# A change to a kernel

A Trainium2 kernel in Tile. Each change is traced through the code before it is run; then its result is given, and at the end why.

## The inputs

From the reference program:

~~~python
D_MODEL = 1024
BATCH = 1
SEQ = 1024
DEPTH = 1
A_HEADS = 8
A_HEAD_DIM = 64
A_WIDTH = A_HEADS * A_HEAD_DIM
IDX_HEADS = 8
IDX_DIM = 32
INDEX_TOPK = 256
SPARSE_Q_BLOCK = 64
N_BUCKETS = 32
MAX_DISTANCE = 128
B_HEADS = 4
B_KEY_DIM = 64
B_VAL_DIM = 128
B_KEY_WIDTH = B_HEADS * B_KEY_DIM
B_WIDTH = B_HEADS * B_VAL_DIM
GATE_RANK = 16
GATE_TEMP = 16.0
GLA_CHUNK = 64
MIX_WIDTH = A_WIDTH + B_WIDTH
PROJ_SPLITS = (A_WIDTH, A_WIDTH, A_WIDTH,
               IDX_HEADS * IDX_DIM, IDX_DIM, IDX_HEADS,
               B_KEY_WIDTH, B_KEY_WIDTH, B_WIDTH,
               GATE_RANK, B_WIDTH)
PROJ_WIDTH = 3 * A_WIDTH + IDX_HEADS * IDX_DIM + IDX_DIM + IDX_HEADS + 2 * B_KEY_WIDTH + B_WIDTH + GATE_RANK + B_WIDTH
N_GROUPS = 4
EXPERTS_PER_GROUP = 8
N_EXPERTS = N_GROUPS * EXPERTS_PER_GROUP
EXPERT_TOPK = 2
D_EXPERT = 256
EPS = 1e-6
kernel_name = "hymba_dsa_gla_hier_moe_layer"
_drawn_inputs = setup_inputs
def setup_inputs(seed: int = 0) -> dict:
    key = jax.random.key(seed)
    ks = jax.random.split(key, 20)
    f32 = jnp.float32
    nrm = lambda k, shape, scale: jax.random.normal(k, shape, f32) * scale
    return {
        "x": nrm(ks[0], (BATCH, SEQ, D_MODEL), 1.0),
        "norm1_g": 1.0 + nrm(ks[1], (DEPTH, D_MODEL), 0.01),
        "w_in": nrm(ks[2], (DEPTH, D_MODEL, PROJ_WIDTH), D_MODEL ** -0.5),
        "q_norm_g": 1.0 + nrm(ks[3], (DEPTH, A_HEAD_DIM), 0.01),
        "k_norm_g": 1.0 + nrm(ks[4], (DEPTH, A_HEAD_DIM), 0.01),
        "rel_bias": nrm(ks[5], (N_BUCKETS, A_HEADS), 0.5),
        "gla_gate_w2": nrm(ks[6], (DEPTH, GATE_RANK, B_KEY_WIDTH), GATE_RANK ** -0.5),
        "gla_gate_b": nrm(ks[7], (DEPTH, B_KEY_WIDTH), 0.1),
        "gla_out_norm_g": 1.0 + nrm(ks[8], (DEPTH, B_VAL_DIM), 0.01),
        "w_out": nrm(ks[9], (DEPTH, MIX_WIDTH, D_MODEL), MIX_WIDTH ** -0.5),
        "norm2_g": 1.0 + nrm(ks[10], (DEPTH, D_MODEL), 0.01),
        "w_router_group": nrm(ks[11], (DEPTH, D_MODEL, N_GROUPS), D_MODEL ** -0.5),
        "b_router_group": nrm(ks[12], (DEPTH, N_GROUPS), 0.01),
        "w_router_expert": nrm(ks[13], (DEPTH, D_MODEL, N_EXPERTS), D_MODEL ** -0.5),
        "b_router_expert": nrm(ks[14], (DEPTH, N_EXPERTS), 0.01),
        "w_exp_gate": nrm(ks[15], (DEPTH, N_EXPERTS, D_MODEL, D_EXPERT), D_MODEL ** -0.5),
        "w_exp_up": nrm(ks[16], (DEPTH, N_EXPERTS, D_MODEL, D_EXPERT), D_MODEL ** -0.5),
        "w_exp_down": nrm(ks[17], (DEPTH, N_EXPERTS, D_EXPERT, D_MODEL), D_EXPERT ** -0.5),
    }
def setup_inputs(seed=0):
    import zlib
    import numpy as np
    out = dict(_drawn_inputs(seed))
    spreads = {}
    factors = {'norm1_g': 2.768,
     'q_norm_g': 8.0,
     'k_norm_g': 8.0,
     'gla_out_norm_g': 4.208,
     'norm2_g': 3.089,
     'b_router_group': 4.868,
     'b_router_expert': 4.497}
    for name, (base, spread) in spreads.items():
        noise = np.random.default_rng([zlib.crc32(name.encode()), seed]).standard_normal(out[name].shape)
        drawn = base * np.exp(spread * noise) if base else spread * noise
        out[name] = __import__('jax').numpy.asarray(drawn.astype(out[name].dtype))
    for name, factor in factors.items():
        out[name] = (out[name] * factor).astype(out[name].dtype)
    return out
~~~

## The kernel

This version passes the check below. Parts that the changes do not touch are left out, as marked.

~~~python
from contextlib import ExitStack
from statistics import NormalDist
import numpy as np
import concourse.bass as bass
import concourse.tile as tile
from concourse import mybir
from concourse._compat import with_exitstack
F32 = mybir.dt.float32
F32R = mybir.dt.float32r
F16 = mybir.dt.float16
BF = mybir.dt.bfloat16
I32 = mybir.dt.int32
U8 = mybir.dt.uint8
AF = mybir.ActivationFunctionType
OP = mybir.AluOpType
AX = mybir.AxisListType
PSUM = bass.MemoryType.PSUM
DRAM = bass.MemoryType.DRAM
P = 128
S = 1024
D = 1024
NT = S // P
KC = D // P
EPS = 1e-6
QA, KA, VA, IQ, GLR, QB, KB, VB, RG = 0, 512, 1024, 1536, 2856, 1832, 2088, 2344, 2872
TOPK = 256
TARGET = 252.0
NSEARCH = 7
NEG = -1e30
MARK = -3e38
OUTSIDE = -2e38
MARK_T = -2.5e38
CAP = 96
NE = 32
WBUFS = 10
LOG_FLOOR = -21.0 * 16.0
LEVELS = (64, 32, 16, 8)
BUCKET_START = [0, 1, 2, 3, 4, 5, 6, 7, 8, 9, 10, 11, 12, 13, 14, 15, 16, 19, 21, 24, 27, 31, 35, 40, 46, 52, 59,
                67, 77, 87, 99, 113]
CF_ZQ = 0
CF_CS = CF_ZQ + 6
CF_TOK = CF_CS + 6
CF_IOTA8 = CF_TOK + NT
CF_FILL = CF_IOTA8 + 8
CF_STEP = CF_FILL + NT
CF_IDENT = CF_STEP + 4
CF_N = CF_IDENT + P
CH_TRI = 0
CH_ONE = P
CH_IOTA = 2 * P
CH_N = CH_IOTA + NE
# ... lines 52 to 71 left out
    ch = np.zeros((P, CH_N), np.float32)
# ... lines 73 to 82 left out
def layer(ctx, tc, x, norm1_g, w_in, q_norm_g, k_norm_g, rel_bias, gla_gate_w2, gla_gate_b, gla_out_norm_g, w_out,
# ... lines 84 to 86 left out
    V, A, G, T = nc.vector, nc.scalar, nc.gpsimd, nc.tensor
    def dump(name, ap):
        if name in dbg:
            nc.sync.dma_start(dbg[name], ap)
    def f32(ap):
        return ap.bitcast(F32)
    A.preload_act_table_set("natural_log_exp_and_others")
    const = ctx.enter_context(tc.tile_pool(name="const", bufs=1, side="left"))
    p_psum = ExitStack()
    psum = p_psum.enter_context(tc.tile_pool(name="psum", bufs=2, space=PSUM))
    n_mm = 3
    dram = ctx.enter_context(tc.tile_pool(name="dram", bufs=1, space=DRAM))
    def ps_pj():
        return psum.tile([P, 512], F32, tag="pj", name="pj", bufs=2)
    def ps_tp():
        return psum.tile([P, 4, P], F32, tag="tp", name="tp", bufs=2)
    def ps_mm():
        return psum.tile([P, 512], F32, tag="mm", name="mm", bufs=n_mm)
    def rsqrt(pool, y, ss, scale, bias, n, eng=None):
        e = eng or V
        u = pool.tile([P, n], F32, name="rs_u", tag=f"rs_u{n}")
        w = pool.tile([P, n], F32, name="rs_w", tag=f"rs_w{n}")
        V.tensor_scalar(u, ss, scale, bias, op0=OP.mult, op1=OP.add)
        A.activation(w, u, AF.Ln)
        A.activation(w, w, AF.Exp, scale=-0.5)
        e.tensor_tensor(u, u, w, op=OP.mult)
        e.tensor_tensor(u, u, w, op=OP.mult)
        e.tensor_scalar(u, u, -0.5, 1.5, op0=OP.mult, op1=OP.add)
        e.tensor_tensor(y, w, u, op=OP.mult)
    cf = const.tile([P, CF_N], F32, name="cf")
    nc.sync.dma_start(cf, con[:, :CF_N])
    ident = cf[:, CF_IDENT:CF_IDENT + P]
    ch = const.tile([P, CH_N], F16, name="ch")
    gm = const.tile([P, 5, P], U8, name="gm")
    g1 = const.tile([P, KC], F32, name="g1")
    gvo = const.tile([P, 1], F32, name="gvo")
    gb = const.tile([P, 2], F32, name="gb")
    w2 = const.tile([16, 256], F32, name="w2")
    gqk = const.tile([P, 1], F32, name="gqk")
    gk_ = const.tile([P, 1], F32, name="gk_")
    rstd = const.tile([P, NT], F32, name="rstd")
    nrstd = const.tile([P, NT], F32, name="nrstd")
    ssq = const.tile([P, NT], F32, name="ssq")
    glr = const.tile([P, NT, 16], F32, name="glr")
    small = const
    h2d = dram.tile([S, D + NE], F32, name="h2d")
    skew = dram.tile([8, P, 384], F32, name="skew")
    mixd = [dram.tile([P, KC, P], F32, name=f"mixd{t}") for t in range(NT)]
    rtp = ctx.enter_context(tc.tile_pool(name="rtp", bufs=1, side="left"))
    sel = rtp.tile([P, NT, NE], F16, name="sel")
    gates_k = rtp.tile([P, NT, NE], F32, name="gates_k")
    p_mask = ExitStack()
    mkp = p_mask.enter_context(tc.tile_pool(name="mkp", bufs=1, side="left"))
    maskb = mkp.tile([P, NT * (NT + 1) // 2 * P], BF, name="maskb")
    def mask(t, a=0, b=None):
        o = t * (t + 1) // 2 * P
        return maskb[:, o + a:o + ((t + 1) * P if b is None else b)]
    p_h = ExitStack()
    hp = p_h.enter_context(tc.tile_pool(name="hp", bufs=NT, side="right"))
    wp = p_h.enter_context(tc.tile_pool(name="wp", bufs=WBUFS, side="right"))
    hT = []
    p2 = ExitStack()
    gqp = p2.enter_context(tc.tile_pool(name="gqp", bufs=10, side="right"))
    p1 = ExitStack()
    scp = p1.enter_context(tc.tile_pool(name="scp", bufs=1, side="left"))
    acc = {t: scp.tile([P, (t + 1) * P], F32, name=f"acc{t}") for t in range(2, NT)}
    p1b = ExitStack()
    w1p = p1b.enter_context(tc.tile_pool(name="w1p", bufs=1, side="right"))
    idp = p1b.enter_context(tc.tile_pool(name="idp", bufs=2, side="right"))
    def load_w(pieces, pool=None, width=384):
        wh, wl = [], []
        for kk in range(0, KC, 2):
            raw = wp.tile([P, 2, 384], F32, tag="wr", name="wr", bufs=3)[:, :, :width]
            o = 0
            for c, n in pieces:
                nc.sync.dma_start(raw[:, :, o:o + n],
                                  w_in[0, kk * P:(kk + 2) * P, c:c + n].rearrange("(k p) c -> p k c", p=P))
                o += n
            for k in range(2):
                a = (pool or wp).tile([P, width], F32R, tag=f"wh{kk + k}" if pool else "wh", name="wh")
                b = (pool or wp).tile([P, width], F32R, tag=f"wl{kk + k}" if pool else "wl", name="wl")
                A.activation(a, raw[:, k], AF.Copy)
                (V if pool else G).tensor_tensor(b, raw[:, k], f32(a), op=OP.subtract)
                wh.append(a)
                wl.append(b)
        return wh, wl
    def project(t, w, width=384):
        wh, wl = w
        ps = ps_pj()
        for k in range(KC):
            hh, hl = hT[t][:, 0, k], hT[t][:, 1, k]
            T.matmul(ps[:, :width], hh, wh[k], start=(k == 0), stop=False)
            T.matmul(ps[:, :width], hh, wl[k], start=False, stop=False)
            T.matmul(ps[:, :width], hl, wh[k], start=False, stop=(k == KC - 1))
        return ps
    def prepare(t):
        xt = idp.tile([P, D], F32, name="xt", tag="big", bufs=3)
        nc.sync.dma_start(xt, x[0, t * P:(t + 1) * P])
        hT.append(hp.tile([P, 2, KC, P], F32R, name="hT", tag="hT"))
        sq = idp.tile([P, D], BF, name="sq", tag="sq", bufs=1)
        xsc = idp.tile([P, KC, P], F32, name="xsc", tag="big", bufs=3)
        for hf in range(2):
            tp = ps_tp()
            for k in range(4):
                T.transpose(tp[:, k], xt[:, (hf * 4 + k) * P:(hf * 4 + k + 1) * P], ident)
            hi, lo = (hT[t][:, i, hf * 4:hf * 4 + 4] for i in range(2))
            xs = xsc[:, hf * 4:hf * 4 + 4]
            V.tensor_tensor(xs, tp, g1[:, hf * 4:hf * 4 + 4, None].to_broadcast([P, 4, P]), op=OP.mult)
            A.activation(hi, xs, AF.Copy)
            G.tensor_tensor(lo, xs, f32(hi), op=OP.subtract)
        c = slice(t, t + 1)
        A.activation(sq, xt, AF.Square, accum_out=ssq[:, c])
        rsqrt(idp, rstd[:, c], ssq[:, c], 1.0 / D, EPS, 1)
        V.tensor_scalar(nrstd[:, c], rstd[:, c], -1.0, None, op0=OP.mult)
    with nc.allow_non_contiguous_dma("small parameter"):
        nc.sync.dma_start(g1, norm1_g[0].rearrange("(k p) -> p k", p=P))
    prepare(0)
    w_idx = load_w([(IQ, 296), (GLR, 16)], w1p, 312)
    prepare(1)
    craw = idp.tile([P, CH_N + 5 * P], F32, name="craw", tag="big", bufs=3)
    nc.sync.dma_start(craw, con[:, CF_N:CF_N + CH_N + 5 * P])
    G.tensor_copy(ch, craw[:, :CH_N])
    G.tensor_copy(gm, craw[:, CH_N:].rearrange("p (l t) -> p l t", l=5))
# ... lines 210 to 217 left out
    k4T = w1p.tile([P, S], F32R, name="k4T")
    iww = w1p.tile([P, NT, 8], F32, name="iww")
    q4Ts = {}
    def index(t):
        pj = project(t, w_idx, 312)
        pr = idp.tile([P, 312], F32, name="pr", tag="pr")
        A.activation(pr, pj[:, :312], AF.Copy, scale=rstd[:, t:t + 1])
        V.tensor_scalar(iww[:, t], pr[:, 288:296], 0.0625, None, op0=OP.mult)
        k4 = idp.tile([P, 2, 2, 32], F32R, name="k4", tag="k4")
        ikb = pr[:, None, 256:288].to_broadcast([P, 2, 32])
        V.tensor_copy(k4[:, :, 0], ikb)
        V.tensor_tensor(k4[:, :, 1], ikb, f32(k4[:, :, 0]), op=OP.subtract)
        tp = ps_tp()
        T.transpose(tp[:, 0], f32(k4.rearrange("p a b d -> p (a b d)")), ident)
        A.activation(k4T[:, t * P:(t + 1) * P], tp[:, 0], AF.Copy)
        G.tensor_copy(glr[:, t], pr[:, 296:312])
        if t < 2:
            return
        q4 = idp.tile([P, 8, 2, 2, 32], F32R, name="q4", tag="q4", bufs=1)
        iqb = pr[:, 0:256].rearrange("p (h d) -> p h d", h=8)
        for j in range(2):
            V.tensor_copy(q4[:, :, 0, j], iqb)
        for j in range(2):
            G.tensor_tensor(q4[:, :, 1, j], iqb, f32(q4[:, :, 0, 0]), op=OP.subtract)
        q4T = idp.tile([P, 8, P], F32R, name="q4T", tag="q4T", bufs=2)
        for hf in range(2):
            tp = ps_tp()
            for h in range(4):
                T.transpose(tp[:, h], f32(q4[:, hf * 4 + h].rearrange("p a b d -> p (a b d)")), ident)
            A.activation(q4T[:, hf * 4:hf * 4 + 4], tp, AF.Copy)
        q4Ts[t] = q4T
    def scores(t):
        q4T = q4Ts[t]
        L = (t + 1) * P
        for h in range(8):
            rl = idp.tile([P, S], F32, name="rl", tag="big", bufs=3)
# ... lines 254 to 264 left out
    gq, gv = {}, {}
    def qkv_load(p):
        c = p * P
        return load_w([(QB + c, P), (KB + c, P), (VB + 2 * c, P)])
    def vr_load(p):
        c = p * P
        return load_w([(VB + 2 * c + P, P), (RG + 2 * c, 2 * P)])
    def project_qkv(p, t, w):
        pj = project(t, w)
        gq[p, t] = gqp.tile([P, 384], F32, name="gq", tag="gq", bufs=10)
        A.activation(gq[p, t], pj[:, :384], AF.Copy, scale=rstd[:, t:t + 1])
    def project_vr(p, t, w):
        pj = project(t, w)
        g = gvp.tile([P, 384], F32, name="gv", tag="gv", bufs=10)
        gv[p, t] = g
        A.activation(g[:, :P], pj[:, :P], AF.Copy, scale=rstd[:, t:t + 1])
        e = g[:, P:]
        A.activation(e, pj[:, P:384], AF.Exp, scale=nrstd[:, t:t + 1])
        A.activation(e, e, AF.Ln, bias=1.0)
        A.activation(e, e, AF.Exp, scale=-1.0)
        V.scalar_tensor_tensor(e, pj[:, P:384], rstd[:, t:t + 1], e, op0=OP.mult, op1=OP.mult)
    w = qkv_load(0)
    for t in range(2, NT):
        prepare(t)
    for t in range(NT):
# ... lines 290 to 294 left out
    bkt = w1p.tile([32, 384], F32, name="bkt")
    nc.sync.dma_start(bkt, con[:32, CF_N + CH_N + 5 * P:])
    rb = w1p.tile([32, 8], F32, name="rb")
    nc.sync.dma_start(rb, rel_bias)
    for h in range(8):
        rbb = idp.tile([32, P], F32, name="rbb", tag="rbb")
        V.tensor_scalar(rbb, rb[:, h:h + 1].to_broadcast([32, P]), -1.0, None, op0=OP.mult)
        ps = ps_pj()
        T.matmul(ps[:, :384], rbb, bkt, start=True, stop=True)
        sk = idp.tile([P, 384], F32, name="sk", tag="pr")
        A.activation(sk, ps[:, :384], AF.Copy)
        nc.sync.dma_start(skew[h], sk)
    p1b.close()
    gvp = p2.enter_context(tc.tile_pool(name="gvp", bufs=1, side="right"))
    glp = p2.enter_context(tc.tile_pool(name="glp", bufs=1, side="right"))
    srp = p1.enter_context(tc.tile_pool(name="srp", bufs=2, side="left"))
    st = {n: srp.tile([P, 6], F32, name="st_" + n, bufs=1) for n in
          "s1 s2 mean sd v c lo hi clo chi num den w tmp".split()}
    gei = srp.tile([P, 6], I32, name="gei", bufs=1)
    lti = srp.tile([P, 6], I32, name="lti", bufs=1)
    for t in range(2, NT):
        j = t - 2
        m = t * P
        jk = srp.tile([P, S], F32, name="jk", tag="jk")
        A.activation(jk[:, :m], acc[t][:, :m], AF.Copy, accum_out=st["s1"][:, j:j + 1])
        jk = srp.tile([P, S], F32, name="jk", tag="jk")
# ... lines 321 to 328 left out
    V.scalar_tensor_tensor(st["lo"], st["sd"], -5.0, st["mean"], op0=OP.mult, op1=OP.add)
    V.scalar_tensor_tensor(st["hi"], st["sd"], 5.0, st["mean"], op0=OP.mult, op1=OP.add)
# ... lines 331 to 335 left out
    def search(it):
        for t in range(2, NT):
            j = t - 2
            jk = srp.tile([P, S], F32, name="jk", tag="jk")
            V.tensor_scalar(jk[:, :(t + 1) * P], acc[t], st["v"][:, j:j + 1], None, op0=OP.is_ge, op1=OP.add,
                            accum_out=st["c"][:, j:j + 1])
        V.tensor_scalar(gei, st["c"], TARGET, None, op0=OP.is_ge)
        V.tensor_scalar(lti, st["c"], TARGET, None, op0=OP.is_lt)
        V.copy_predicated(st["lo"], gei, st["v"])
        V.copy_predicated(st["clo"], gei, st["c"])
        V.copy_predicated(st["hi"], lti, st["v"])
        V.copy_predicated(st["chi"], lti, st["c"])
        if it == NSEARCH - 1:
            return
        if it == 0:
            V.tensor_scalar(st["num"], st["c"], -TARGET, None, op0=OP.add)
            V.tensor_tensor(st["num"], st["num"], cf[:, CF_CS:CF_CS + 6], op=OP.mult)
            V.tensor_tensor(st["num"], st["num"], st["sd"], op=OP.mult)
            V.tensor_tensor(st["v"], st["v"], st["num"], op=OP.add)
            V.tensor_tensor(st["v"], st["v"], st["lo"], op=OP.max)
            V.tensor_tensor(st["v"], st["v"], st["hi"], op=OP.min)
        else:
            V.tensor_scalar(st["num"], st["clo"], -TARGET, None, op0=OP.add)
            V.tensor_tensor(st["den"], st["clo"], st["chi"], op=OP.subtract)
            V.reciprocal(st["den"], st["den"])
            V.tensor_tensor(st["num"], st["num"], st["den"], op=OP.mult)
            V.tensor_tensor(st["w"], st["hi"], st["lo"], op=OP.subtract)
            V.tensor_tensor(st["w"], st["w"], st["num"], op=OP.mult)
            V.tensor_tensor(st["v"], st["lo"], st["w"], op=OP.add)
    for it in range(NSEARCH):
        search(it)
    V.tensor_scalar(gei, st["clo"], float(TOPK), None, op0=OP.is_le)
    V.copy_predicated(st["hi"], gei, st["lo"])
    V.copy_predicated(st["chi"], gei, st["clo"])
    V.tensor_scalar(st["c"], st["chi"], -1.0, float(TOPK), op0=OP.mult, op1=OP.add)
    dump("need", st["c"])
    V.tensor_scalar(st["w"], st["c"], 8.0, None, op0=OP.is_gt)
    nbad = const.tile([P, 1], F32, name="nbad")
    V.tensor_reduce(nbad, st["w"], axis=AX.X, op=OP.add)
    zero = srp.tile([P, P], F32, name="zero", tag="zero", bufs=1)
    G.memset(zero, 0.0)
    for t in range(2):
        o = t * P
        if t:
            G.memset(mask(t, 0, P), 0.0)
        G.affine_select(mask(t, o, o + P), zero, pattern=[[-1, P]], compare_op=OP.is_ge, fill=-NEG, base=0,
                        channel_multiplier=1)
    def make_mask(t):
        j = t - 2
        L = (t + 1) * P
        m8 = srp.tile([P, 8], F32, name="m8", tag="m8")
        k8 = srp.tile([P, 8], F32, name="k8", tag="k8")
        kp = srp.tile([P, 8], I32, name="kp", tag="kp")
        b1 = srp.tile([P, S], F32, name="b1", tag="jk")
        V.tensor_scalar(b1[:, :L], acc[t], st["hi"][:, j:j + 1], MARK, op0=OP.is_ge, op1=OP.mult)
        V.tensor_tensor(b1[:, :L], b1[:, :L], acc[t], op=OP.add)
        V.max(m8, b1[:, :L])
        V.memset(k8, -MARK)
        V.tensor_scalar(kp, cf[:, CF_IOTA8:CF_IOTA8 + 8], st["c"][:, j:j + 1], None, op0=OP.is_lt)
        V.copy_predicated(k8, kp, m8)
        b2 = srp.tile([P, S], F32, name="b2", tag="jk")
        V.match_replace(b2[:, :L], k8, b1[:, :L], MARK)
        V.tensor_scalar(mask(t), b2[:, :L], MARK_T, -NEG, op0=OP.is_gt, op1=OP.mult)
    for t in range(2, NT):
        make_mask(t)
    st_s = [glp.tile([P, P], F32, name=f"st_s{p}") for p in range(2)]
    at = [glp.tile([P, 2, 2, P], F32, name=f"at{i}") for i in range(1)]
    for a in at:
        G.memset(a, 0.0)
    def halves(ap, h):
        v = ap.rearrange("p a t -> p (a t)").rearrange("p (n s) -> p n s", s=2 * h)
        return v[:, :, :h], v[:, :, h:]
    def by_head():
        return [ps_mm()[:, :2 * P].rearrange("p (i t) -> p i t", i=2) for _ in range(2)]
    def gla(p, u):
        ts = (2 * u, 2 * u + 1)
        tp = ps_tp()
        for i, t in enumerate(ts):
            T.transpose(tp[:, i], gq[p, t][:, 0:P], ident)
            T.transpose(tp[:, 2 + i], gq[p, t][:, P:2 * P], ident)
        qk = glp.tile([P, 4, P], F32, name="qk", tag="qk")
        A.activation(qk, tp, AF.Copy)
        qT, kTt = qk[:, 0:2], qk[:, 2:4]
        zp = ps_tp()
        for i, t in enumerate(ts):
            T.transpose(zp[:16, 2 + i], glr[:, t], ident)
        glT = glp.tile([16, 2, P], F32, name="glT", tag="glT")
# ... lines 423 to 425 left out
        zb = glp.tile([P, 2, P], F32, name="zb", tag="zb")
        l = glp.tile([P, 2, P], F32, name="l", tag="l")
        A.activation(zb, zp[:, 0:2], AF.Identity, bias=gb[:, p:p + 1])
        A.activation(l, zb, AF.Abs)
        A.activation(l, l, AF.Exp, scale=-1.0)
        A.activation(l, l, AF.Ln, bias=1.0)
        la, lc = zb, l
        V.scalar_tensor_tensor(la, zb, 0.0, l, op0=OP.min, op1=OP.subtract)
        V.tensor_scalar(lc, la, LOG_FLOOR, None, op0=OP.max)
        b = glp.tile([P, 2, P], F32, name="b", tag="b")
        bc = glp.tile([P, 2, P], F32, name="bc", tag="bc")
# ... lines 437 to 439 left out
        dd = glp.tile([P, 6, 2, P], F32, name="dd", tag="dd")
# ... lines 441 to 447 left out
        bcv = bc.rearrange("p a t -> p (a t)").rearrange("p (n s) -> p n s", s=8)
        ddv = dd[:, 5].rearrange("p a t -> p (a t)").rearrange("p (n s) -> p n s", s=8)
        G.tensor_tensor(ddv, bcv, bcv[:, :, 3:4].to_broadcast([P, 32, 8]), op=OP.subtract)
        en = glp.tile([P, 2, P], F32, name="en", tag="en")
        A.activation(en, dd[:, 5], AF.Exp, scale=-0.0625)
        A.activation(dd, dd, AF.Exp, scale=0.0625)
        eb = glp.tile([P, 2, P], F32, name="eb", tag="eb")
        A.activation(eb, b, AF.Exp, scale=0.0625)
        el = glp.tile([P, 2], F32, name="el", tag="el")
        V.tensor_copy(el, eb[:, :, P - 1])
        for i, h in enumerate(LEVELS):
            e0, e1 = halves(dd[:, i], h)
            V.tensor_tensor(e0, halves(kTt, h)[0], e0, op=OP.mult)
            V.tensor_tensor(e1, halves(qT, h)[1], e1, op=OP.mult)
        kd, qd, qc, kc = dd[:, 4], eb, dd[:, 5], en
        V.tensor_tensor(kd, kTt, kd, op=OP.mult)
        V.tensor_tensor(qd, qT, qd, op=OP.mult)
        V.tensor_tensor(qc, qT, qc, op=OP.mult)
        V.tensor_tensor(kc, kTt, kc, op=OP.mult)
        a = at[0]
        rows = (slice(0, 64), slice(64, 128))
# ... lines 469 to 480 left out
        kt = glp.tile([P, 2, P], F32, name="kt", tag="kt")
        A.activation(kt, tk[:, 0:2], AF.Copy)
        po = by_head()
# ... lines 484 to 498 left out
        ms = glp.tile([P, 4], F32, name="ms", tag="ms")
        sq = glp.tile([P, P], F32, name="gsq", tag="gsq")
        for i in range(2):
            for h in range(2):
                A.activation(sq, po[h][:, i], AF.Square, accum_out=ms[:, 2 * i + h:2 * i + h + 1])
        rsqrt(glp, ms, ms, 1.0 / P, 64 * EPS, 4)
        o = glp.tile([P, 2, 2, P], F32, name="o", tag="o")
        for i, t in enumerate(ts):
            for h in range(2):
                V.scalar_tensor_tensor(o[:, i, h], po[h][:, i], ms[:, 2 * i + h:2 * i + h + 1],
# ... lines 509 to 513 left out
        oT = glp.tile([P, 4, P], F32, name="oT", tag="oT")
        A.activation(oT, tp, AF.Copy)
        for i, t in enumerate(ts):
            nc.sync.dma_start(mixd[t][:, 4 + 2 * p:6 + 2 * p], oT[:, 2 * i:2 * i + 2])
    w = vr_load(0)
    for t in range(NT):
        project_vr(0, t, w)
    w = qkv_load(1)
    for u in range(4):
        gla(0, u)
        project_qkv(1, 2 * u, w)
        project_qkv(1, 2 * u + 1, w)
    w = vr_load(1)
    for t in range(4):
        project_vr(1, t, w)
    nb16 = const.tile([P, 1], F16, name="nb16")
    V.tensor_copy(nb16, nbad)
    pf = ps_pj()
    T.matmul(pf[0:1, 0:1], nb16, ch[:, CH_ONE:CH_ONE + 1], start=True, stop=True)
    flag = const.tile([1, 1], I32, name="flag")
    V.tensor_copy(flag, pf[0:1, 0:1])
    rv = nc.vector.value_load(flag[0:1, 0:1], min_val=0, max_val=6 * P)
    with tc.If(rv > 0):
        for t in range(2, NT):
            m8 = srp.tile([P, 8], F32, name="fm8", tag="m8")
# ... lines 539 to 544 left out
    ap1 = p_att.enter_context(tc.tile_pool(name="ap1", bufs=1, side="left"))
    kT = [ap1.tile([P, 2, S], F32R, name="kT0", tag="kT0"), None]
    va = [ap1.tile([P, NT, P], F32, name="va0", tag="va0"), None]
    def a_load(p):
        return load_w([(QA + p * P, P), (KA + p * P, P), (VA + p * P, P)])
    qparts = {}
    def evac_att(p, t, pj, pool, tag=None):
        qk = pool.tile([P, 4, 64], F32, name="aqk", tag="aqk")
        A.activation(qk.rearrange("p h d -> p (h d)"), pj[:, :256], AF.Copy, scale=rstd[:, t:t + 1])
        A.activation(va[p % 2][:, t], pj[:, 256:384], AF.Copy, scale=rstd[:, t:t + 1])
        sq = pool.tile([P, 4, 64], F32, name="asq", tag="asq")
        A.activation(sq, qk, AF.Square)
        sm = pool.tile([P, 4], F32, name="asm", tag="asm")
        V.tensor_reduce(sm, sq, axis=AX.X, op=OP.add)
        rsqrt(pool, sm, sm, 1.0 / 64, EPS, 4)
        qk2 = pool.tile([P, 4, 2, 64], F32, name="qk2", tag="qk2")
        V.tensor_tensor(qk2, qk[:, :, None, :].to_broadcast([P, 4, 2, 64]),
                        sm[:, :, None, None].to_broadcast([P, 4, 2, 64]), op=OP.mult)
        tp = psum.tile([P, 4, P], F32, tag="po", name="po", bufs=1) if tag else ps_tp()
        for h in range(4):
            T.transpose(tp[:, h], qk2[:, h].rearrange("p a d -> p (a d)"), ident)
        qp = ap1.tile([P, 2, 2, P], F32R, name="qp", tag="qp", bufs=9)
        qparts[p, t] = qp
        A.activation(qp[:, 0], tp[:, 0:2], AF.Copy, scale=gqk)
        V.scalar_tensor_tensor(qp[:, 1], tp[:, 0:2], gqk, f32(qp[:, 0]), op0=OP.mult, op1=OP.subtract)
        dst = kT[p % 2][:, :, t * P:(t + 1) * P]
        A.activation(dst, tp[:, 2:4], AF.Copy)
        V.tensor_tensor(dst[64:128], tp[64:128, 2:4], f32(dst[64:128]), op=OP.subtract)
    wa = a_load(0)
    for u in range(4):
        gla(1, u)
        if u < 2:
            project_vr(1, 2 * u + 4, w)
            project_vr(1, 2 * u + 5, w)
        else:
            for t in range(4 * u - 8, 4 * u - 4):
                evac_att(0, t, project(t, wa), ap1, "po")
    p2.close()
    ap2 = p_att.enter_context(tc.tile_pool(name="ap2", bufs=1, side="left"))
    kT[1] = ap2.tile([P, 2, S], F32R, name="kT1")
    va[1] = ap2.tile([P, NT, P], F32, name="va1")
    atp = p_att.enter_context(tc.tile_pool(name="atp", bufs=2, side="left"))
    bts = {}
    def load_bias(p):
        bts[p] = atp.tile([P, 2, 256], F32, name="bt", tag="bt")
        for i in range(2):
            src = bass.AP(tensor=skew.tensor, offset=skew.offset + (2 * p + i) * P * 384 + 127,
                          ap=[[383, P], [1, 256]])
            nc.sync.dma_start(bts[p][:, i], src)
    def attend(p, t, keep=None):
        L = (t + 1) * P
        near = min(L, 256)
        far = L - near
        qp = qparts[p, t]
        pts = []
        for i in range(2):
            cb = atp.tile([P, 256], F32, name="cb", tag="cb")
            G.tensor_tensor(cb[:, :near], bts[p][:, i, 256 - near:], mask(t, far, L), op=OP.add)
            z = atp.tile([P, S], F32, name="z", tag="z", bufs=3)
            mx = atp.tile([P, 4], F32, name="mx", tag="mx", bufs=4)
# ... lines 605 to 618 left out
            pt = atp.tile([P, NT, P], F32, name="pt", tag="pt", bufs=3)
# ... lines 620 to 629 left out
        po = psum.tile([P, 512], F32, tag="po", name="po", bufs=1)
# ... lines 631 to 637 left out
        oa = atp.tile([P, P], F32, name="oa", tag="oa")
# ... lines 639 to 650 left out
    psum = p_psum.enter_context(tc.tile_pool(name="psum2", bufs=2, space=PSUM))
    n_mm = 2
    p6 = ExitStack()
    wop = p6.enter_context(tc.tile_pool(name="wop", bufs=1, side="right"))
    woh = [wop.tile([P, D], F32R, name=f"woh{k}") for k in range(KC)]
    wol = [wop.tile([P, D], F32R, name=f"wol{k}") for k in range(KC)]
    mxp = p_att.enter_context(tc.tile_pool(name="mxp", bufs=2, side="left"))
    g2b = mxp.tile([P, D], F32, name="g2b", bufs=1)
    g2 = mxp.tile([P, KC], F32, name="g2", bufs=1)
    wr = mxp.tile([P, KC, 36], F32, name="wr", bufs=1)
    rbias = mxp.tile([P, 36], F32, name="rbias", bufs=1)
    for k in range(KC):
        wraw = mxp.tile([P, D], F32, name="wraw", tag="xt2", bufs=3)
# ... lines 664 to 679 left out
    lacc = rtp.tile([P, 8, 4, 2, 3], F32, name="lacc")
    count = rtp.tile([P, NE], F16, name="count")
    pos = rtp.tile([P, NT, NE], F32, name="pos")
    def extend_lists(t):
# ... lines 684 to 692 left out
        free = mxp.tile([P, NE], F32, name="free", tag="free", bufs=1)
        V.tensor_scalar(free, sel[:, t], -1.0, 1.0, op0=OP.mult, op1=OP.add)
        slot = mxp.tile([P, NE], F32, name="slot", tag="slot", bufs=1)
        V.scalar_tensor_tensor(slot, free, cf[:, CF_FILL + t:CF_FILL + t + 1], pos[:, t], op0=OP.mult, op1=OP.add)
        ge = mxp.tile([P, 4, NE], F16, name="lge", tag="lge", bufs=1)
        V.tensor_tensor(ge, slot[:, None, :].to_broadcast([P, 4, NE]),
                        cf[:, CF_STEP:CF_STEP + 4, None].to_broadcast([P, 4, NE]), op=OP.is_ge)
        low = mxp.tile([P, NE], F16, name="low", tag="low", bufs=1)
        V.scalar_tensor_tensor(slot, ge[:, 1], -32.0, slot, op0=OP.mult, op1=OP.add)
        V.scalar_tensor_tensor(slot, ge[:, 2], -32.0, slot, op0=OP.mult, op1=OP.add)
        V.tensor_scalar(low, slot, 1000.0, None, op0=OP.min)
        bb = mxp.tile([P, NE, 32], F16, name="bb", tag="bb", bufs=1)
# ... lines 705 to 707 left out
        aa = mxp.tile([P, 2, 3, NE], F16, name="aa", tag="aa", bufs=1)
# ... lines 709 to 720 left out
    def last_attend(t):
        xt = xts[t] = mxp.tile([P, D], F32, name="xt2", tag="xt2", bufs=3)
        nc.sync.dma_start(xt, x[0, t * P:(t + 1) * P])
        mt = mts[t] = mxp.tile([P, KC, P], F32, name="mt", tag="mt")
        nc.sync.dma_start(mt[:, 0:3], mixd[t][:, 0:3])
        nc.sync.dma_start(mt[:, 4:8], mixd[t][:, 4:8])
        attend(3, t, mt[:, 3])
    def project_out(t):
        mt, xt = mts[t], xts[t]
        mhl = (ap1 if t % 2 else mxp).tile([P, 2, KC, P], F32R, name="mhl", tag="kT0" if t % 2 else "mhl", bufs=1)
        mh, ml = mhl[:, 0], mhl[:, 1]
        A.activation(mh, mt, AF.Copy)
        V.tensor_tensor(ml, mt, f32(mh), op=OP.subtract)
# ... lines 734 to 741 left out
    def route(t):
        x2 = xts[t]
        h2T = ap1.tile([P, KC, P], F32, name="h2T", tag="va0")
        for hf in range(2):
# ... lines 746 to 752 left out
        pr = rts[t] = psum.tile([P, 512], F32, tag="rt", name="rt", bufs=1) if t < NT - 2 else ps_pj()
        for k in range(KC):
            T.matmul(pr[:, :36], h2T[:, k], wr[:, k], start=(k == 0), stop=(k == KC - 1))
        jk = ap1.tile([P, D], BF, name="jk2", tag="qk2")
        h2 = mxp.tile([P, D + NE], F32, name="h2", tag="h2", bufs=1)
        sm = mxp.tile([P, 16], F32, name="sm", tag="sm")
        A.activation(jk, x2, AF.Square, accum_out=sm[:, 0:1])
        rsqrt(mxp, sm[:, 0:1], sm[:, 0:1], 1.0 / D, EPS, 1)
        lg = mxp.tile([P, 40], F32, name="lg", tag="lg")
# ... lines 762 to 764 left out
        m8 = mxp.tile([P, 8], F32, name="gm8", tag="gm8")
# ... lines 766 to 768 left out
        mr = mxp.tile([P, 8], F32, name="mr", tag="mr")
        V.match_replace(mr, m8, lg[:, 0:8], MARK)
        V.tensor_scalar(mr, mr, MARK_T, NEG, op0=OP.is_gt, op1=OP.mult)
        eg = mxp.tile([P, 4], F32, name="eg", tag="eg")
        A.activation(eg, lg[:, 0:4], AF.Exp, bias=sm[:, 1:2], accum_out=sm[:, 2:3])
        em = mxp.tile([P, 4, 8], F32, name="em", tag="em")
# ... lines 775 to 777 left out
        k8 = mxp.tile([P, 8], F32, name="gk8", tag="gk8")
# ... lines 779 to 781 left out
        mr2 = mxp.tile([P, NE], F32, name="mr2", tag="mr2")
# ... lines 783 to 786 left out
        ex = mxp.tile([P, NE], F32, name="ex", tag="ex")
        A.activation(ex, emf, AF.Exp, bias=sm[:, 3:4])
# ... lines 789 to 805 left out
    ewps = [p7.enter_context(tc.tile_pool(name="ewp", bufs=3, side="right"))]
    slots = [0, 0, 0, 1]
    def load_expert(e, q=nc.sync):
        pool = ewps[slots[e % 4]]
        wgu = pool.tile([P, KC, 2, 256], F32, name="wgu", tag="wgu")
        wd = pool.tile([P, 2, D], F32, name="wd", tag="wd")
        q.dma_start(wgu[:, :, 0], w_exp_gate[0, e].rearrange("(k p) f -> p k f", p=P))
        q.dma_start(wgu[:, :, 1], w_exp_up[0, e].rearrange("(k p) f -> p k f", p=P))
        q.dma_start(wd, w_exp_down[0, e].rearrange("(c p) d -> p c d", p=P))
        return wgu, wd
# ... lines 816 to 822 left out
    psum = p_psum.enter_context(tc.tile_pool(name="psum3", bufs=2, space=PSUM))
# ... lines 824 to 826 left out
    ne = rtp.tile([P, NE], F32, name="ne")
# ... lines 828 to 833 left out
    mine = rtp.tile([P, NE], I32, name="mine")
    V.tensor_scalar(mine, ne, cf[:, CF_TOK:CF_TOK + 1], None, op0=OP.is_gt)
    idx = rtp.tile([P, NE], I32, name="idx")
# ... lines 837 to 840 left out
    over = rtp.tile([1, 1], F32, name="over")
    V.tensor_reduce(over, ne[0:1], axis=AX.X, op=OP.max)
    overi = rtp.tile([1, 1], I32, name="overi")
# ... lines 844 to 846 left out
    ewps.append(p7.enter_context(tc.tile_pool(name="ewq", bufs=1, side="right")))
    exp_ = p7.enter_context(tc.tile_pool(name="exp", bufs=2, side="left"))
    spl = p7.enter_context(tc.tile_pool(name="spl", bufs=14, side="left"))
    def split_weights(wgu, wd):
        units = [wgu[:, k].rearrange("p a f -> p (a f)") for k in range(KC)]
        units += [wd[:, c, h * 512:(h + 1) * 512] for c in range(2) for h in range(2)]
        parts = []
        for i, u in enumerate(units):
            hi = spl.tile([P, 512], F32R, name="ehi", tag="ehi")
            lo = spl.tile([P, 512], F32R, name="elo", tag="elo")
            A.activation(hi, u, AF.Copy)
            (G if i % 4 == 3 else V).tensor_tensor(lo, u, f32(hi), op=OP.subtract)
            parts.append((hi, lo))
        return parts
    def split_tokens(xg, n):
        xT = exp_.tile([P, 2, KC, n], F32R, name="xT", tag="xT")
        for hf in range(2):
            tp = ps_tp()
            for k in range(4):
                T.transpose(tp[:, k, :n], xg[:n, (hf * 4 + k) * P:(hf * 4 + k + 1) * P], ident[:n, :n])
            ks = slice(hf * 4, hf * 4 + 4)
            A.activation(xT[:, 0, ks], tp[:, :, :n], AF.Copy)
            V.tensor_tensor(xT[:, 1, ks], tp[:, :, :n], f32(xT[:, 0, ks]), op=OP.subtract)
        return xT
    def three(ps, x, y, first, last):
        T.matmul(ps, x[0], y[0], start=first, stop=False)
        T.matmul(ps, x[0], y[1], start=False, stop=False)
        T.matmul(ps, x[1], y[0], start=False, stop=last)
    def up(xT, parts, gate, n):
        pu = ps_pj()
        for k in range(KC):
            three(pu[:n], (xT[:, 0, k], xT[:, 1, k]), parts[k], k == 0, k == KC - 1)
        sl = exp_.tile([P, 256], F32, name="sl", tag="sl")
        A.activation(sl[:n], pu[:n, 0:256], AF.Silu)
        V.scalar_tensor_tensor(sl[:n], sl[:n], gate, pu[:n, 256:512], op0=OP.mult, op1=OP.mult)
        return sl
    def down(sl, parts, n, store):
# ... lines 884 to 886 left out
        hTt = exp_.tile([P, 2, 2, n], F32R, name="hTt", tag="hTt")
        A.activation(hTt[:, 0], tp[:, 0:2, :n], AF.Copy)
        V.tensor_tensor(hTt[:, 1], tp[:, 0:2, :n], f32(hTt[:, 0]), op=OP.subtract)
        y = exp_.tile([P, D], F32, name="y", tag="y")
        for hf in range(2):
# ... lines 892 to 899 left out
    def fetch(e):
        xg = exp_.tile([P, D + NE], F32, name="xg", tag="xg", bufs=3)
        G.indirect_dma_start(out=xg[:CAP], out_offset=None, in_=h2d[:],
                             in_offset=bass.IndirectOffsetOnAxis(ap=idx[:CAP, e:e + 1], axis=0))
        return xg
    def store_to(e):
        def store(y):
            G.indirect_dma_start(out=out[0], out_offset=bass.IndirectOffsetOnAxis(ap=idx[:CAP, e:e + 1], axis=0),
                                 in_=y[:CAP], in_offset=None, compute_op=OP.add)
        return store
# ... lines 910 to 925 left out
    god = dram.tile([NE, P, NT], F32, name="god")
    with tc.If(nov > CAP):
        gov = exp_.tile([P, NE, NT], F32, name="gov", bufs=1)
# ... lines 929 to 932 left out
        with tc.For_i(0, NE, 1) as e:
            wgu = ewps[0].tile([P, KC, 2, 256], F32, name="wgu", tag="wgu")
            nc.sync.dma_start(wgu[:, :, 0], w_exp_gate[0, bass.ds(e, 1)].rearrange("o (k p) f -> p (o k) f", p=P))
            nc.sync.dma_start(wgu[:, :, 1], w_exp_up[0, bass.ds(e, 1)].rearrange("o (k p) f -> p (o k) f", p=P))
            wd = ewps[0].tile([P, 2, D], F32, name="wd", tag="wd")
            nc.sync.dma_start(wd, w_exp_down[0, bass.ds(e, 1)].rearrange("o (c p) d -> p (o c) d", p=P))
            parts = split_weights(wgu, wd)
            ge = exp_.tile([P, NT], F32, name="ge", tag="ge")
            nc.sync.dma_start(ge, god[bass.ds(e, 1)].rearrange("o p t -> p (o t)"))
            for t in range(NT):
                xg = exp_.tile([P, D + NE], F32, name="xg", tag="xg", bufs=3)
                nc.sync.dma_start(xg[:, :D], h2d[t * P:(t + 1) * P, :D])
                def store(y, t=t):
                    G.dma_start(out[0, t * P:(t + 1) * P], y, accum_op=OP.add)
# ... lines 947 to 949 left out
def key_chunks(t):
    L = (t + 1) * P
    if L <= 512:
        return [(0, L)]
    first = 384 if L in (640, 896) else 512
    return [(0, first), (first, L - first)]
_INS = ['x', 'norm1_g', 'w_in', 'q_norm_g', 'k_norm_g', 'rel_bias', 'gla_gate_w2', 'gla_gate_b', 'gla_out_norm_g',
        'w_out', 'norm2_g', 'w_router_group', 'b_router_group', 'w_router_expert', 'b_router_expert', 'w_exp_gate',
        'w_exp_up', 'w_exp_down']
def kernel(**inputs):
# ... lines 960 to 964 left out
    for name, a in named:
        arrays[f"in_{name}_dram"] = a
        args.append(nc.dram_tensor(f"in_{name}_dram", a.shape, mybir.dt.from_np(a.dtype), kind="ExternalInput").ap())
    args.append(nc.dram_tensor("out_0_dram", (1, S, D), F32, kind="ExternalOutput").ap())
# ... lines 969 to 973 left out
~~~

## The check

Each version is built for the chip and then run in the instruction-level simulator with its race detector on. The run must end, and the outputs must be finite and agree with the reference within bounds. A version can fail by a data race, a semaphore race, a deadlock, NaN or inf, wrong values, a read of memory that it has not written, or a refusal by the build. The simulator fills memory that was never written with NaN and refuses most reads of bytes that still belong to an earlier tile. Tile gives a tile its slot at its first write; tiles of one tag take their slots in the order in which the code first writes them, while other ready work may be reordered; a deadlock over slots is found when the kernel is built.

## Change 1, to the kernel above

~~~diff
--- before.py
+++ after.py
@@ -32,7 +32,8 @@
 MARK_T = -2.5e38
 CAP = 96
 NE = 32
-WBUFS = 10
+WBUFS = 9
+GBUFS = 9
 LOG_FLOOR = -21.0 * 16.0
 LEVELS = (64, 32, 16, 8)
 BUCKET_START = [0, 1, 2, 3, 4, 5, 6, 7, 8, 9, 10, 11, 12, 13, 14, 15, 16, 19, 21, 24, 27, 31, 35, 40, 46, 52, 59,
@@ -193,7 +194,7 @@
             xs = xsc[:, hf * 4:hf * 4 + 4]
             V.tensor_tensor(xs, tp, g1[:, hf * 4:hf * 4 + 4, None].to_broadcast([P, 4, P]), op=OP.mult)
             A.activation(hi, xs, AF.Copy)
-            G.tensor_tensor(lo, xs, f32(hi), op=OP.subtract)
+            (G if hf else V).tensor_tensor(lo, xs, f32(hi), op=OP.subtract)
         c = slice(t, t + 1)
         A.activation(sq, xt, AF.Square, accum_out=ssq[:, c])
         rsqrt(idp, rstd[:, c], ssq[:, c], 1.0 / D, EPS, 1)
@@ -203,10 +204,6 @@
     prepare(0)
     w_idx = load_w([(IQ, 296), (GLR, 16)], w1p, 312)
     prepare(1)
-    craw = idp.tile([P, CH_N + 5 * P], F32, name="craw", tag="big", bufs=3)
-    nc.sync.dma_start(craw, con[:, CF_N:CF_N + CH_N + 5 * P])
-    G.tensor_copy(ch, craw[:, :CH_N])
-    G.tensor_copy(gm, craw[:, CH_N:].rearrange("p (l t) -> p l t", l=5))
     with nc.allow_non_contiguous_dma("small parameter"):
         nc.sync.dma_start(gvo, gla_out_norm_g.rearrange("o p -> p o"))
         nc.sync.dma_start(gb, gla_gate_b[0].rearrange("(k p) -> p k", p=P))
@@ -238,7 +235,7 @@
         for j in range(2):
             V.tensor_copy(q4[:, :, 0, j], iqb)
         for j in range(2):
-            G.tensor_tensor(q4[:, :, 1, j], iqb, f32(q4[:, :, 0, 0]), op=OP.subtract)
+            V.tensor_tensor(q4[:, :, 1, j], iqb, f32(q4[:, :, 0, 0]), op=OP.subtract)
         q4T = idp.tile([P, 8, P], F32R, name="q4T", tag="q4T", bufs=2)
         for hf in range(2):
             tp = ps_tp()
@@ -271,11 +268,11 @@
         return load_w([(VB + 2 * c + P, P), (RG + 2 * c, 2 * P)])
     def project_qkv(p, t, w):
         pj = project(t, w)
-        gq[p, t] = gqp.tile([P, 384], F32, name="gq", tag="gq", bufs=10)
+        gq[p, t] = gqp.tile([P, 384], F32, name="gq", tag="gq", bufs=GBUFS)
         A.activation(gq[p, t], pj[:, :384], AF.Copy, scale=rstd[:, t:t + 1])
     def project_vr(p, t, w):
         pj = project(t, w)
-        g = gvp.tile([P, 384], F32, name="gv", tag="gv", bufs=10)
+        g = gvp.tile([P, 384], F32, name="gv", tag="gv", bufs=GBUFS)
         gv[p, t] = g
         A.activation(g[:, :P], pj[:, :P], AF.Copy, scale=rstd[:, t:t + 1])
         e = g[:, P:]
@@ -283,9 +280,13 @@
         A.activation(e, e, AF.Ln, bias=1.0)
         A.activation(e, e, AF.Exp, scale=-1.0)
         V.scalar_tensor_tensor(e, pj[:, P:384], rstd[:, t:t + 1], e, op0=OP.mult, op1=OP.mult)
-    w = qkv_load(0)
     for t in range(2, NT):
         prepare(t)
+    w = qkv_load(0)
+    craw = idp.tile([P, CH_N + 5 * P], F32, name="craw", tag="big", bufs=3)
+    nc.sync.dma_start(craw, con[:, CF_N:CF_N + CH_N + 5 * P])
+    G.tensor_copy(ch, craw[:, :CH_N])
+    G.tensor_copy(gm, craw[:, CH_N:].rearrange("p (l t) -> p l t", l=5))
     for t in range(NT):
         index(t)
         project_qkv(0, t, w)
@@ -296,14 +297,11 @@
     nc.sync.dma_start(bkt, con[:32, CF_N + CH_N + 5 * P:])
     rb = w1p.tile([32, 8], F32, name="rb")
     nc.sync.dma_start(rb, rel_bias)
-    for h in range(8):
-        rbb = idp.tile([32, P], F32, name="rbb", tag="rbb")
-        V.tensor_scalar(rbb, rb[:, h:h + 1].to_broadcast([32, P]), -1.0, None, op0=OP.mult)
-        ps = ps_pj()
-        T.matmul(ps[:, :384], rbb, bkt, start=True, stop=True)
-        sk = idp.tile([P, 384], F32, name="sk", tag="pr")
-        A.activation(sk, ps[:, :384], AF.Copy)
-        nc.sync.dma_start(skew[h], sk)
+    ps = ps_pj()
+    T.matmul(ps[:8, :384], rb, bkt, start=True, stop=True)
+    sk = w1p.tile([8, 384], F32, name="sk")
+    A.activation(sk, ps[:8, :384], AF.Copy, scale=-1.0)
+    nc.sync.dma_start(skew, sk[:, None, :].to_broadcast([8, P, 384]))
     p1b.close()
     gvp = p2.enter_context(tc.tile_pool(name="gvp", bufs=1, side="right"))
     glp = p2.enter_context(tc.tile_pool(name="glp", bufs=1, side="right"))
@@ -362,24 +360,23 @@
             V.tensor_tensor(st["w"], st["hi"], st["lo"], op=OP.subtract)
             V.tensor_tensor(st["w"], st["w"], st["num"], op=OP.mult)
             V.tensor_tensor(st["v"], st["lo"], st["w"], op=OP.add)
-    for it in range(NSEARCH):
-        search(it)
-    V.tensor_scalar(gei, st["clo"], float(TOPK), None, op0=OP.is_le)
-    V.copy_predicated(st["hi"], gei, st["lo"])
-    V.copy_predicated(st["chi"], gei, st["clo"])
-    V.tensor_scalar(st["c"], st["chi"], -1.0, float(TOPK), op0=OP.mult, op1=OP.add)
-    dump("need", st["c"])
-    V.tensor_scalar(st["w"], st["c"], 8.0, None, op0=OP.is_gt)
     nbad = const.tile([P, 1], F32, name="nbad")
-    V.tensor_reduce(nbad, st["w"], axis=AX.X, op=OP.add)
-    zero = srp.tile([P, P], F32, name="zero", tag="zero", bufs=1)
-    G.memset(zero, 0.0)
-    for t in range(2):
-        o = t * P
-        if t:
-            G.memset(mask(t, 0, P), 0.0)
-        G.affine_select(mask(t, o, o + P), zero, pattern=[[-1, P]], compare_op=OP.is_ge, fill=-NEG, base=0,
-                        channel_multiplier=1)
+    def search_end():
+        V.tensor_scalar(gei, st["clo"], float(TOPK), None, op0=OP.is_le)
+        V.copy_predicated(st["hi"], gei, st["lo"])
+        V.copy_predicated(st["chi"], gei, st["clo"])
+        V.tensor_scalar(st["c"], st["chi"], -1.0, float(TOPK), op0=OP.mult, op1=OP.add)
+        dump("need", st["c"])
+        V.tensor_scalar(st["w"], st["c"], 8.0, None, op0=OP.is_gt)
+        V.tensor_reduce(nbad, st["w"], axis=AX.X, op=OP.add)
+        zero = srp.tile([P, P], F32, name="zero", tag="zero", bufs=1)
+        G.memset(zero, 0.0)
+        for t in range(2):
+            o = t * P
+            if t:
+                G.memset(mask(t, 0, P), 0.0)
+            G.affine_select(mask(t, o, o + P), zero, pattern=[[-1, P]], compare_op=OP.is_ge, fill=-NEG, base=0,
+                            channel_multiplier=1)
     def make_mask(t):
         j = t - 2
         L = (t + 1) * P
@@ -396,8 +393,6 @@
         b2 = srp.tile([P, S], F32, name="b2", tag="jk")
         V.match_replace(b2[:, :L], k8, b1[:, :L], MARK)
         V.tensor_scalar(mask(t), b2[:, :L], MARK_T, -NEG, op0=OP.is_gt, op1=OP.mult)
-    for t in range(2, NT):
-        make_mask(t)
     st_s = [glp.tile([P, P], F32, name=f"st_s{p}") for p in range(2)]
     at = [glp.tile([P, 2, 2, P], F32, name=f"at{i}") for i in range(1)]
     for a in at:
@@ -407,13 +402,14 @@
         return v[:, :, :h], v[:, :, h:]
     def by_head():
         return [ps_mm()[:, :2 * P].rearrange("p (i t) -> p i t", i=2) for _ in range(2)]
-    def gla(p, u):
+    stage = {}
+    def gla1(p, u):
         ts = (2 * u, 2 * u + 1)
         tp = ps_tp()
         for i, t in enumerate(ts):
             T.transpose(tp[:, i], gq[p, t][:, 0:P], ident)
             T.transpose(tp[:, 2 + i], gq[p, t][:, P:2 * P], ident)
-        qk = glp.tile([P, 4, P], F32, name="qk", tag="qk")
+        qk = glp.tile([P, 4, P], F32, name="qk", tag="qk", bufs=2)
         A.activation(qk, tp, AF.Copy)
         qT, kTt = qk[:, 0:2], qk[:, 2:4]
         zp = ps_tp()
@@ -437,7 +433,7 @@
         for i in range(2):
             V.tensor_tensor_scan(b[:, i], la[:, i], la[:, i], 0.0, op0=OP.add, op1=OP.bypass)
             V.tensor_tensor_scan(bc[:, i], lc[:, i], lc[:, i], 0.0, op0=OP.add, op1=OP.bypass)
-        dd = glp.tile([P, 6, 2, P], F32, name="dd", tag="dd")
+        dd = glp.tile([P, 6, 2, P], F32, name="dd", tag="dd", bufs=2)
         for i, h in enumerate(LEVELS):
             b0, b1 = halves(b, h)
             d0, d1 = halves(dd[:, i], h)
@@ -448,12 +444,12 @@
         bcv = bc.rearrange("p a t -> p (a t)").rearrange("p (n s) -> p n s", s=8)
         ddv = dd[:, 5].rearrange("p a t -> p (a t)").rearrange("p (n s) -> p n s", s=8)
         G.tensor_tensor(ddv, bcv, bcv[:, :, 3:4].to_broadcast([P, 32, 8]), op=OP.subtract)
-        en = glp.tile([P, 2, P], F32, name="en", tag="en")
+        en = glp.tile([P, 2, P], F32, name="en", tag="en", bufs=2)
         A.activation(en, dd[:, 5], AF.Exp, scale=-0.0625)
         A.activation(dd, dd, AF.Exp, scale=0.0625)
-        eb = glp.tile([P, 2, P], F32, name="eb", tag="eb")
+        eb = glp.tile([P, 2, P], F32, name="eb", tag="eb", bufs=2)
         A.activation(eb, b, AF.Exp, scale=0.0625)
-        el = glp.tile([P, 2], F32, name="el", tag="el")
+        el = glp.tile([P, 2], F32, name="el", tag="el", bufs=2)
         V.tensor_copy(el, eb[:, :, P - 1])
         for i, h in enumerate(LEVELS):
             e0, e1 = halves(dd[:, i], h)
@@ -464,6 +460,10 @@
         V.tensor_tensor(qd, qT, qd, op=OP.mult)
         V.tensor_tensor(qc, qT, qc, op=OP.mult)
         V.tensor_tensor(kc, kTt, kc, op=OP.mult)
+        stage[p, u] = dd, qd, qc, kc, kd, el
+    def gla2(p, u):
+        ts = (2 * u, 2 * u + 1)
+        dd, qd, qc, kc, kd, el = stage.pop((p, u))
         a = at[0]
         rows = (slice(0, 64), slice(64, 128))
         for lv in range(5):
@@ -502,7 +502,7 @@
             for h in range(2):
                 A.activation(sq, po[h][:, i], AF.Square, accum_out=ms[:, 2 * i + h:2 * i + h + 1])
         rsqrt(glp, ms, ms, 1.0 / P, 64 * EPS, 4)
-        o = glp.tile([P, 2, 2, P], F32, name="o", tag="o")
+        o = glp.tile([P, 4, P], F32, name="o", tag="qk", bufs=2).rearrange("p (i h) d -> p i h d", i=2)
         for i, t in enumerate(ts):
             for h in range(2):
                 V.scalar_tensor_tensor(o[:, i, h], po[h][:, i], ms[:, 2 * i + h:2 * i + h + 1],
@@ -511,21 +511,41 @@
         for i in range(2):
             for h in range(2):
                 T.transpose(tp[:, 2 * i + h], o[:, i, h], ident)
-        oT = glp.tile([P, 4, P], F32, name="oT", tag="oT")
+        oT = glp.tile([P, 4, P], F32, name="oT", tag="qk", bufs=2)
         A.activation(oT, tp, AF.Copy)
         for i, t in enumerate(ts):
             nc.sync.dma_start(mixd[t][:, 4 + 2 * p:6 + 2 * p], oT[:, 2 * i:2 * i + 2])
     w = vr_load(0)
-    for t in range(NT):
+    gla1(0, 0)
+    for t in range(4):
         project_vr(0, t, w)
+    search(0)
+    for t in range(4, NT):
+        project_vr(0, t, w)
+    search(1)
     w = qkv_load(1)
+    gla1(0, 1)
     for u in range(4):
-        gla(0, u)
+        gla2(0, u)
         project_qkv(1, 2 * u, w)
         project_qkv(1, 2 * u + 1, w)
+        if u < 2:
+            search(2 * u + 2)
+            search(2 * u + 3)
+            gla1(0, u + 2)
+        elif u == 2:
+            search(6)
+            search_end()
+    gla1(1, 0)
+    make_mask(2)
+    make_mask(3)
+    make_mask(4)
     w = vr_load(1)
     for t in range(4):
         project_vr(1, t, w)
+    gla1(1, 1)
+    for t in range(5, NT):
+        make_mask(t)
     nb16 = const.tile([P, 1], F16, name="nb16")
     V.tensor_copy(nb16, nbad)
     pf = ps_pj()
@@ -563,7 +583,7 @@
         tp = psum.tile([P, 4, P], F32, tag="po", name="po", bufs=1) if tag else ps_tp()
         for h in range(4):
             T.transpose(tp[:, h], qk2[:, h].rearrange("p a d -> p (a d)"), ident)
-        qp = ap1.tile([P, 2, 2, P], F32R, name="qp", tag="qp", bufs=9)
+        qp = ap1.tile([P, 2, 2, P], F32R, name="qp", tag="qp", bufs=8)
         qparts[p, t] = qp
         A.activation(qp[:, 0], tp[:, 0:2], AF.Copy, scale=gqk)
         V.scalar_tensor_tensor(qp[:, 1], tp[:, 0:2], gqk, f32(qp[:, 0]), op0=OP.mult, op1=OP.subtract)
@@ -572,13 +592,13 @@
         V.tensor_tensor(dst[64:128], tp[64:128, 2:4], f32(dst[64:128]), op=OP.subtract)
     wa = a_load(0)
     for u in range(4):
-        gla(1, u)
+        gla2(1, u)
         if u < 2:
             project_vr(1, 2 * u + 4, w)
             project_vr(1, 2 * u + 5, w)
-        else:
-            for t in range(4 * u - 8, 4 * u - 4):
-                evac_att(0, t, project(t, wa), ap1, "po")
+            gla1(1, u + 2)
+        for t in range(2 * u, 2 * u + 2):
+            evac_att(0, t, project(t, wa), ap1, "po")
     p2.close()
     ap2 = p_att.enter_context(tc.tile_pool(name="ap2", bufs=1, side="left"))
     kT[1] = ap2.tile([P, 2, S], F32R, name="kT1")
~~~

### Trace

1. Hunks in order.
   - `WBUFS` goes 10 to 9 (slots of `wh` and `wl` in `wp`); `GBUFS = 9` is new.
   - `prepare`: half of `lo` moves to Vector.
   - `craw`, `ch` and `gm` move after the prepares (tag `big`).
   - `index`: the `q4` subtract moves to Vector.
   - `gq` and `gv` go 10 to 9 slots; `qkv_load(0)` comes after the prepares.
   - The eight-trip bias loop becomes one matmul, an [8,384] `sk` and one broadcast DMA to `skew`.
   - `search_end` becomes a function.
   - `gla` is split into `gla1` and `gla2`; `qk`, `dd`, `en`, `eb` and `el` get 2 slots, and `o` and `oT` join tag `qk`.
   - Searches, masks and projections are interleaved.
   - `qp` goes 9 to 8.
   - The last loop runs `evac_att` two tiles per trip from `u = 0`.

2. Engine moves. `V.tensor_tensor(lo, xs, f32(hi), ...)` reads SBUF `xs` and SBUF `hi` and writes SBUF, all starting at partition 0. The `q4` subtract has the same placement. Both are legal Vector operands, and Tile orders them by their tiles. Closed.

3. `craw`. Does anything read `ch` or `gm` before the moved copies? The printed readers come later: `nb16` against `ch[:, CH_ONE...]` stands after the masks. `gm` has no printed reader; the GLA lines are partly left out, and the first GLA call stands after the copies. Tag `big` has 3 slots and `craw` is written after the last `xsc`, whose readers are all in `prepare`. No blockage there.

4. Bias. `T.matmul(ps[:8, :384], rb, bkt)` has lhsT [32,8] and rhs [32,384], so the output is [8,384]: 384 fp32 is within one bank. Row h equals what each of the 128 rows held before, and the negation moved to `scale=-1.0`. The DMA source repeats each row P times and the destination `skew` is [8,128,384]. The Trainium skill's DMA page says that a source may repeat, and the destination names each element once. Its outer dim of 8 limits engines, which costs time only.

5. `stage` and tag `qk`. `gla1(0,0)` writes qk #1 and `gla1(0,1)` writes #2. `gla2(0,0)` then writes `o` as #3, which needs #1 released; the readers of `qT` and `kTt` printed are all in `gla1`. `oT` #4 needs #2 or `o` released: the printed readers of #2 are likewise all in `gla1`, and `o`'s last readers are the transposes that `oT` copies. `gla1(0,2)` writes #5, which needs `o` released by its four transposes. Middle trip `u = 1`: `gla2(0,1)` and then `gla1(0,3)` repeat the pattern. The inner level code is partly left out and is not guessed at.
   - `dd`, two slots: (0,0) and (0,1) are live, (0,0) is popped in `gla2(0,0)`, then (0,2) is written. For p = 1, (1,0) and (1,1) follow `gla2(0,3)`, and (1,2) follows `gla2(1,0)`. At most two are live.

6. `gq` with 9 slots. Eight hold p = 0. At `u = 0`, once `gla1(0,0)` and `gla2(0,0)` are done with tiles 0 and 1, gq(1,0) takes the spare and gq(1,1) a released one. At `u = 3`, `gla1(0,3)` was already issued in trip 1 and `gla2(0,3)` stands ahead of the trip's projections, so all old tiles have been read. `gv`: p = 1 tiles are first written after all `gla2(0, u)`; eight tiles fit nine slots. Enough.

7. Searches. `search(0)` to `search(6)` appear once each in order: 0, 1, then 2 and 3 at `u = 0`, 4 and 5 at `u = 1`, 6 at `u = 2`, followed by `search_end()`. `nbad` is created before it and written inside it; `make_mask` begins later. Order kept.

8. Weights, up to `vr_load(1)`. Each `load_w` into `wp` takes 8 `wh` and 8 `wl`. With 9 slots, does a new set overlap a set still in use? `qkv_load(0)` ends its uses in the index loop, before `vr_load(0)`; that set ends at `project_vr(0,7)`, before `qkv_load(1)`; that one ends at `project_qkv(1,7)`, before `vr_load(1)`. In each case the old set's last use stands ahead of the new set's first use, so the old slots drain.

9. Weights, last loop. `w = vr_load(1)` is used by `project_vr(1, t, w)` for t = 0..3, then in trips `u = 0` (t = 4, 5) and `u = 1` (t = 6, 7). `wa = a_load(0)` comes before the loop. New order of the projections:
   - `u = 0`: vr 4, vr 5, `project(0, wa)`, `project(1, wa)`
   - `u = 1`: vr 6, vr 7, `project(2, wa)`, `project(3, wa)`

   Sets `w` and `wa` together have 16 `wh` tiles for 9 slots. `w` holds 8 until vr 7, because `project` reads every `wh[k]` at every t. So of `wa` only `wh[0]` gets the ninth slot; `wh[1]` waits for a release of a `w` tile, hence for `project_vr(1, 7, w)`.

10. Can the scheduler run vr 6 and vr 7 ahead of the two attention projections? Each `project` begins with `ps = ps_pj()`, tag `pj`, `bufs=2`, and tiles of one tag are first written in code order. The `pj` tile of `project(0, wa)` can be first written, since `wh[0]` of `wa` is present, but its accumulation stops at k = 1 for lack of `wh[1]`. The tile of `project(1, wa)` takes the other slot and stops at the same place. The tile of vr 6 is third: it needs one of those two slots, and a slot is free only after the group finishes and `evac_att` reads it. If vr 6 may not pass them at all, the outcome is the same.

11. The cycle is closed: vr 6 waits for a `pj` slot held by `project(0, wa)`; that waits for `wh[1]` of `wa`; that waits for a `w` tile's slot; that waits for vr 6 and vr 7. The `wl` tiles make the same cycle. In the version before, `evac_att` stood only in trips `u >= 2`, after vr 7, so the `w` set drained. Would the old value of 10 have mattered? Only `wh[0]` and `wh[1]` of `wa` would have fitted, so the loop order is the cause.

12. Remaining. `evac_att` uses tag `po` with one slot, one per call, released by its evacuations. `qp` with 8 slots holds the eight tiles (0, t); the later order is partly left out (attend region), so nothing is claimed. The growth in `glp` is a few KiB and is offset by shared tags and smaller rings; a total cannot be formed from the printed lines.

13. Weighing. The one certain fault is the slot cycle in the last GLA loop, independent of schedule: 16 live weight tiles against 9 slots, and two stalled `pj` tiles ahead of vr 6. A space refusal is only possible and unsupported. The forecast is that the build will find a deadlock over slots.

Verdict before the run: it deadlocks (chance of passing: 4 in 100).

### Result

The version deadlocked.

~~~text
DeadlockException: Deadlock detected!
Tile wh_3650 (needed by I-3652, InstActivation from kernel.py::169) is waiting for a slot of tag 'wh' (without tag= or offset=, a tile's tag is its name) of pool 'wp' (bufs=9); all of that tag's slots are held by wh_2962, wh_2966, wh_2973, wh_2977, wh_2984, wh_2988, wh_2995, wh_2999, wh_3646.
Tile wr_3678 (needed by I-3679, InstDMACopy from kernel.py::163) is waiting for a slot of tag 'wr' (without tag= or offset=, a tile's tag is its name) of pool 'wp' (bufs=3); all of that tag's slots are held by wr_3642, wr_3654, wr_3666.
Tile pj_4097 (needed by I-4098, InstMatmult from kernel.py::179) is waiting for a slot of tag 'pj' (without tag= or offset=, a tile's tag is its name) of pool 'psum' (bufs=2); all of that tag's slots are held by pj_3899, pj_3952.
If the tiles on a line above must be live at the same time, raise bufs= for their tag or give some of them another tag.
  line 989, in kernel: with tile.TileContext(nc) as tc:
~~~

## Trying a fix

Steps 9 to 11 found this. The nine holders of tag `wh` are the eight `w` tiles, wh_2962 to wh_2999, and wh_3646, `wa`'s first; wh_3650 is its second. pj_3899 and pj_3952 are likely the two stalled attention projections, and pj_4097 likely vr 6.

~~~diff
--- before.py
+++ after.py
@@ -594,7 +594,8 @@
     for u in range(4):
         gla2(1, u)
+        if u == 0:
+            for t in range(4, NT):
+                project_vr(1, t, w)
         if u < 2:
-            project_vr(1, 2 * u + 4, w)
-            project_vr(1, 2 * u + 5, w)
             gla1(1, u + 2)
         for t in range(2 * u, 2 * u + 2):
~~~

All uses of `w` now precede the first `project(0, wa)`, so its `wh` and `wl` slots drain, and attention still runs two tiles per trip. The eight `gv` tiles of p = 1 fit nine slots, since every p = 0 tile was read in `gla2(0, u)`. No pool grows. The main risk is a hidden fault: `qp` with 8 slots depends on the left-out attend order, and the left-out GLA lines may read a staged tile. A pass is likelier. Chance of passing: 76 in 100.

The patched version passed the check.

The build now orders every instruction and the check passes, so the patch cures the fault; this version was not run on a chip. The `qp` and staged-tile risks of the forecast did not appear in this run. Given up is the spread of `project_vr` for tiles 6 and 7, now in trip `u = 0`. Sixteen `wh` and `wl` slots would also break the cycle, if they fit. The forecast's claim on `gv` reads rests partly on left-out lines.

## Why change 1 failed

The deciding rule is the one under "The check": tiles of one tag are first written in code order, so a third `pj` tile cannot pass two that are stalled. The slot counts in the code and the message do the rest.

On a chip. The build stops while the instructions are being ordered, so no program exists and nothing reaches a chip.

The trace in hindsight. Steps 9 to 11 decided it and hold. The message confirms the `wh` and `pj` waits. It also names `wr`, which the trace did not mention: with three slots taken, it is a consequence, since the raw tiles cannot be converted. The message lists no `wl` wait: the subtract that writes `wa`'s second `wl` tile reads wh_3650, so it was itself held up behind that tile.

Step 6 rests partly on left-out GLA lines, since columns 256 to 384 of `gq` have no printed reader; steps 3, 5 and 12 also lean on left-out lines. The patched version keeps the slot counts of those steps and passes, which settles their conclusions for this check, though not who reads those columns. No second fault was named.

To carry over. When a change moves uses of a newly loaded weight set ahead of the last uses of the old one, count both sets against the tag's slots, and check whether the early users also hold the accumulator slots that the old set's last users need.
